# A change to a kernel

A Trainium2 kernel in raw Bass. Each change is traced through the code before it is run; then its result is given, and at the end why.

## The inputs

From the reference program:

~~~python
D_MODEL = 1024
BATCH = 1
SEQ = 512
DEPTH = 1
HGRN_KDIM = 128
HGRN_VDIM = 128
HGRN_HEADS = D_MODEL // HGRN_KDIM
HGRN_WIDTH = HGRN_HEADS * HGRN_KDIM
GLA_CHUNK = 64
SG_CHUNK = 128
SG_GROUP_CH = 128
SG_GROUPS = D_MODEL // SG_GROUP_CH
SG_WIDTH = SG_GROUPS * SG_GROUP_CH
IN_SPLITS = (HGRN_WIDTH, HGRN_WIDTH, HGRN_WIDTH, HGRN_WIDTH, HGRN_WIDTH,
             SG_WIDTH, SG_WIDTH, SG_WIDTH, D_MODEL, D_MODEL)
IN_WIDTH = 5 * HGRN_WIDTH + 3 * SG_WIDTH + 2 * D_MODEL
RMS_EPS = 1e-6
LN_EPS = 1e-5
LB_FLOOR = 1e-20
DEPTH_2 = 2
GRID_W = 64
CTX_LEN = 256
N_MIXERS = 2
BLK = 128
WINDOW = 128
ROPE_BASE = 10000.0
EPS = 1e-6
NEG_INF = -1e30
A_HEADS = 16
A_KV_HEADS = 4
A_GROUP = A_HEADS // A_KV_HEADS
A_HEAD_DIM = 64
A_WIDTH = A_HEADS * A_HEAD_DIM
A_KV_WIDTH = A_KV_HEADS * A_HEAD_DIM
A_IN = A_WIDTH + 2 * A_KV_WIDTH + A_WIDTH
B_HEADS = 16
B_NOPE = 64
B_ROPE = 32
B_V = 64
B_Q_RANK = 256
B_KV_RANK = 128
B_WIDTH = B_HEADS * B_V
_drawn_inputs = setup_inputs
def setup_inputs(seed=0):
    out = dict(first_inputs(seed))
    for name, value in second_inputs(seed + 1).items():
        if name != "x":
            out[name + "_2"] = value
    return out
def setup_inputs(seed=0):
    import zlib
    import numpy as np
    out = dict(_drawn_inputs(seed))
    spreads = {}
    factors = {'gnorm_w': 3.68,
     'ln_w': 5.623,
     'ln_b': 8.0,
     'b_s': 3.073,
     'norm_g_0_2': 8.0,
     'ada_b_0_2': 3.962,
     'a_sinks_0_2': 8.0,
     'norm_g_1_2': 8.0,
     'ada_b_1_2': 5.299,
     'b_q_norm_1_2': 8.0,
     'b_kv_norm_1_2': 8.0}
    for name, (base, spread) in spreads.items():
        noise = np.random.default_rng([zlib.crc32(name.encode()), seed]).standard_normal(out[name].shape)
        drawn = base * np.exp(spread * noise) if base else spread * noise
        out[name] = __import__('jax').numpy.asarray(drawn.astype(out[name].dtype))
    for name, factor in factors.items():
        out[name] = (out[name] * factor).astype(out[name].dtype)
    return out
~~~

## The kernel

This version passes the check below. Parts that the changes do not touch are left out, as marked.

~~~python
import concourse.bass as bass
from concourse import mybir
from contextlib import ExitStack
F32 = mybir.dt.float32
F32R = mybir.dt.float32r
U8 = mybir.dt.uint8
ACT = mybir.ActivationFunctionType
ALU = mybir.AluOpType
AX = mybir.AxisListType
P = 128
D = 1024
KT = D // P
S = 512
NT = S // P
C = 256
HEADS = 8
PAIRS = HEADS // 2
GCH = 8
STRIP = 256
# ... lines 20 to 24 left out
HEAD_STRIPS = ("q", "v", "ff", "ada", "ada", "fb", "i", "ada", "ada", "ga")
GATE_STRIPS = ("u|gb", "u|gb")
# ... lines 27 to 38 stand in the diff
B_QK = B_NOPE + B_ROPE
ALL = C + S
# ... lines 41 to 44 left out
class Phase:
    def __init__(self, before, iters, strips, counted=True):
        self.iters, self.strips = iters, strips
        self.split = [i for i, s in enumerate(strips) if s != "ada"]
        self.n0 = before.n0 + before.iters * len(before.strips) if before else 0
        self.k0 = before.k0 + before.iters * len(before.split) if before else 0
        self.a0 = before.a0 + before.iters * (len(before.strips) - len(before.split)) if before else 0
        self.per = 2 * len(self.split) if counted else 0
        self.t0 = before.t0 + before.iters * before.per if before else 0
        assert len(strips) % 2 == 0 and len(self.split) % 2 == 0
        self.last = before.strips[-2:] if before else ()
    def n(self, it, s):
        return len(self.strips) * it + (self.n0 + s)
    def k(self, it, s):
        return len(self.split) * it + (self.k0 + sum(i < s for i in self.split))
    def t(self, it, s):
        return self.per * it + (self.t0 + 2 * sum(i < s for i in self.split) * (self.per > 0))
    def w(self, s):
        return sum(i < s for i in self.split) % 2
    def j(self, s):
        return sum(i < s and i not in self.split for i in range(len(self.strips)))
# ... lines 66 to 71 stand in the diff
        place = {"at": (nc.sbuf_base + 63) // 64 * 64}
        def at(name, shape, dtype, offset):
            return nc.alloc_sbuf_tensor_at(name, shape, dtype, offset=offset)
        def region(nbytes):
            start = place["at"]
            place["at"] += (nbytes + 31) // 32 * 32
            assert place["at"] <= nc.sbuf_usable_end, place["at"] - nc.sbuf_usable_end
            return start
        KB = 1024
        r_raw, r_w = region(16 * KB), region(32 * KB)
        r_h, r_ya, r_yb = region(32 * KB), region(32 * KB), region(32 * KB)
        raw = at("raw", [P, 2, 2048], F32, r_raw)
# ... lines 84 to 95 left out
        a_diag = at("a_diag", [P, 2, NT, P], F32, r_ya + 16 * KB)
        a_128 = at("a_128", [P, 2, NT, P], F32, r_ya + 20 * KB)
# ... lines 98 to 104 stand in the diff
        f_b = at("f_b", [P, 2, S], F32, r_yb + 24 * KB)
        k_two = at("k_two", [P, 2, S], F32, r_yb + 24 * KB)
        k_sum = at("k_sum", [P, 2, S], F32, r_yb + 28 * KB)
        tot_a = at("tot_a", [P, 2, S], F32, r_yb + 28 * KB)
        r_vs = region(16 * KB)
        r_y = region(16 * KB)
        r_tmp = region(8 * KB)
        r_s = region(20 * KB)
# ... lines 113 to 199 left out
        kv_st = at("kv_st", [P, 3, NT + NC], F32, r_masks + 288)
        fw2 = at("fw2", [P, KT + 1], F32, r_masks + 384)
# ... lines 202 to 208 stand in the diff
        masks = at("masks", [P, 7, P], U8, r_masks)
        masks_f = at("masks_f", [P, 7, P], F32, r_ya)
        vec_rows = at("vec_rows", [P, P], F32, r_tmp)
        vec = at("vec", [P, P], F32, region(512))
# ... lines 213 to 218 left out
        VROWS = rows
        N_CONST = 16 * (3 + len(ROW))
# ... lines 221 to 231 stand in the diff
        c_sig = at("c_sig", [P, 2, KT], F32, region(64))
        r_gms = region(64)
        g_ms = at("g_ms", [P, 2, 2 * NT], F32, r_gms)
        x0_st = at("x0_st", [P, 3, NT], F32, r_gms)
# ... lines 236 to 243 stand in the diff
        v_stat = at("v_stat", [P, NT, 2], F32, r_mv)
        v_rstd = at("v_rstd", [P, NT], F32, r_mv + 32)
        ln_rows = at("ln_rows", [P, P], F32, r_tmp + 512)
        ln_cols = at("ln_cols", [P, 2 * GCH], F32, r_mv + 64)
        sink8 = at("sink8", [P, A_HEADS], F32, region(64))
        mods = at("mods", [P, 2, KT], F32, region(64))
        ps = ctx.enter_context(nc.psum_tensor("ps", [P, 8, S], F32))
        def sem(name):
            return ctx.enter_context(nc.semaphore(name))
        s_raw = [sem("s_raw0"), sem("s_raw1")]
        s_hi = sem("s_hi")
        s_lo = sem("s_lo")
        s_proj = sem("s_proj")
        s_ada = sem("s_ada")
        s_adasb = sem("s_adasb")
        s_adasum = sem("s_adasum")
        s_adaev = sem("s_adaev")
# ... lines 261 to 267 left out
        s_setup = sem("s_setup")
        s_lbx = sem("s_lbx")
        s_x = [sem(f"s_xin{n}") for n in range(NT)]
        s_aw = s_x[0:2]
# ... lines 272 to 301 left out
        s_wsum = sem("s_wsum")
        s_mix = sem("s_mix")
        s_yb = sem("s_yb")
# ... lines 305 to 404 left out
        w_in = t["w_in"][0, :, :].rearrange("(k p) n -> p k n", p=P)
        IN = {n: i * D for i, n in enumerate(
            ("q", "ff", "fb", "i", "ga", "u", "v", "gb", "ma", "mb"))}
        ada0 = t["ada_w_0_2"].rearrange("(k p) n -> p k n", p=P)
        ada1 = t["ada_w_1_2"].rearrange("(k p) n -> p k n", p=P)
# ... lines 410 to 417 stand in the diff
        a_kv = Phase(a_q, 1, ("k", "v"))
        a_g = Phase(a_kv, 2, ("g", "g"))
        a_out = Phase(a_g, 2, ("o", "o"))
        b_in = Phase(a_out, 1, ("cq", "kv"))
        b_g = Phase(b_in, 2, ("g", "g"))
        b_v = Phase(b_g, 1, ("v", "v"), counted=False)
# ... lines 424 to 429 stand in the diff
            return list(range(NC)) + (list(range(max(i - 1, NC), min(i + 2, NC + NT))) if i >= NC else [])
        QUADS = [(g, i) for g in range(A_KV) for i in range(NC + NT)]
        BLOCKS = [[(g, b) for b in quad_blocks(i)] for g, i in QUADS]
        FIRST = [sum(len(b) for b in BLOCKS[:x]) for x in range(A_QUADS + 1)]
# ... lines 434 to 441 left out
        def k_of(a, slot, n=STRIP):
            return a[:, slot, 0:KT * n].rearrange("p (k n) -> p k n", k=KT)
# ... lines 444 to 449 left out
        def _(sp):
            sp.dma_start(ident[:, :], t["ident"]).then_inc(s_const, 16)
            for n in range(NT):
                sp.dma_start(x_tok[:, n, :], t["x"][0, n * P:(n + 1) * P, :]).then_inc(s_x[n], 16)
            sp.dma_start(k_of(raw, 0), w_in[:, :, IN[HEAD_STRIPS[0]]:IN[HEAD_STRIPS[0]] + STRIP]).then_inc(s_raw[0], 32)
            for name in tuple(ROW)[5:]:
                sp.dma_start(vec_rows[ROW[name][0]:sum(ROW[name]), :], vector(name)).then_inc(s_const, 16)
# ... lines 457 to 479 stand in the diff
            sp.dma_start(bs_all[:, :, :].rearrange("p g t -> p (g t)"), t["b_s"].rearrange("o g t -> o (g t)").partition_broadcast(P)).then_inc(s_lnp, 16)
            for it in range(1, PAIRS):
                heads_it(it)
            for it in range(gates.iters):
# ... lines 484 to 487 left out
            def merge_it(it):
                c = it * STRIP
                for s, kind in enumerate(MERGE_STRIPS):
                    if kind in ("ma", "mb"):
                        src = w_in[:, :, bass.ds(c + IN[kind], STRIP)]
                    else:
                        src = (wpa if kind == "pa" else wpb)[:, :, bass.ds(c, STRIP)]
# ... lines 495 to 505 stand in the diff
            sp.dma_start(x_again[:, :, :], t["x"][0, :, :].rearrange("(n p) d -> p n d", p=P)).then_inc(s_x2, 16)
            for it in range(1, merge.iters):
                merge_it(it)
            for it in range(outs.iters):
                for s in range(2):
                    load(outs, it, s, [(k_of(raw, s % 2), w_out[:, :, (2 * it + s) * STRIP:(2 * it + s + 1) * STRIP])])
                    if not (it or s):
                        sp.wait_ge(s_proj, merge.t(merge.iters - 1, MERGE_STRIPS.index("pa")) + 2)
                        sp.dma_start(c_tok[:, :, :], t["ctx_2"][0, :, :].rearrange("(n p) d -> p n d", p=P)).then_inc(s_in2, 16)
            sp.wait_ge(s_xt, 2 * KT)
            sp.dma_start(cos_a[:, :], t["cos_a"]).then_inc(s_taba, 16)
            sp.dma_start(sin_a[:, :], t["sin_a"]).then_inc(s_taba, 16)
            sp.dma_start(sink8[:, :], t["a_sinks_0_2"].partition_broadcast(P)).then_inc(s_taba, 16)
# ... lines 519 to 527 left out
            sp.wait_ge(s_free, a_g.t0)
            sp.dma_start(mask_a[:, :], t["mask_a"]).then_inc(s_mska, 16)
# ... lines 530 to 532 left out
            for g in range(1, A_KV):
                if g == 2:
                    sp.wait_ge(s_asc, 4 * (NC + NT))
# ... lines 536 to 555 left out
            for m in range(B_HEADS // 2):
                if m >= 2:
                    sp.wait_ge(s_lo, b_up.k0 + m - 1)
                src = uq[:, :, 2 * m * B_QK:(2 * m + 2) * B_QK].rearrange("p k (h c) -> p k h c", h=2)
# ... lines 560 to 571 left out
        def _(act):
            def hi(ph, it, s, used=None, c=slice(0, 2 * D)):
# ... lines 574 to 579 left out
                nc.scalar.activation(w_hi[:, ph.w(s), c], raw[:, s % 2, c], ACT.Copy).then_inc(s_hi, 1)
            act.wait_ge(s_ones, 1)
            nc.scalar.activation(x0_st[:, 2, :], ones[:, 0:NT], ACT.Sqrt).then_inc(s_warm, 1)
            for n, name in enumerate(("ln_w", "ln_b")):
                act.dma_start(ln_rows[n * GCH:(n + 1) * GCH, :], t[name].rearrange("a b -> (a b)").rearrange("(k p) -> k p", p=P)).then_inc(s_const, 16)
            for name in tuple(ROW)[:5]:
                act.dma_start(vec_rows[ROW[name][0]:sum(ROW[name]), :], vector(name)).then_inc(s_const, 16)
            def hi_half(n):
                c = slice(n * D, (n + 1) * D)
                nc.scalar.activation(w_hi[:, 0, c], raw[:, 0, c], ACT.Copy).then_inc((s_hi0, s_hi)[n], 1)
# ... lines 590 to 597 left out
            for n in range(2, NT):
                nc.scalar.activation(x_tok[:, n, :], x_tok[:, n, :], ACT.Copy, scale=x0_st[:, 2, n:n + 1]).then_inc(s_xsa, 1)
# ... lines 600 to 603 left out
            for k in range(KT):
                act.wait_ge(s_xt, k + 1)
                nc.scalar.activation(h_hi[:, k, :], ps[:, k, :], ACT.Copy, scale=cols("norm_w")[:, k:k + 1]).then_inc(s_hh, 1)
            def set_up():
                act.wait_ge(s_wst, 1)
                nc.scalar.activation(wsT[:, :, :].rearrange("p g s -> p (g s)"), ps[:, 4:6, :].rearrange("p a s -> p (a s)"), ACT.Copy).then_inc(s_wst, 1)
                nc.scalar.activation(c_sig[:, :, :], c_raw, ACT.Sigmoid).then_inc(s_setup, 1)
# ... lines 611 to 622 stand in the diff
                    if kind == "ada":
                        continue
                    x = heads.split.index(s)
                    if x + 1 < NSPLIT_H:
                        hi(heads, it, heads.split[x + 1])
                    else:
                        hi(heads, it + 1, 0)
                    for j in range(2):
# ... lines 631 to 633 left out
                        act.wait_ge(s_proj, heads.t(it, s) + j + 1)
                        bank, a, b = ps[:, j, :], tmp[:, 2 * j, :], tmp[:, 2 * j + 1, :]
                        if kind != "i" and not (first and s == 0):
                            act.wait_ge(s_free, heads.t(it, s) + j - 1)
                        if kind == "v":
                            nc.scalar.activation(a, bank, ACT.Square).then_inc(s_sig, 1)
# ... lines 640 to 643 left out
                        elif kind in ("ff", "fb"):
                            nc.scalar.activation(a, bank, ACT.Sigmoid)
                            nc.scalar.activation(b, bank, ACT.Sigmoid, scale=-1.0).then_inc(s_sig, 1)
                        elif kind in ("q", "ga"):
# ... lines 648 to 660 stand in the diff
            def side_of(dst, src, b, side):
                d, x = [flat(a).rearrange("p (n a b) -> p n a b", a=2, b=b)[:, :, side, :] for a in (dst, src)]
                return nc.scalar.activation(d, x, ACT.Copy)
# ... lines 664 to 672 left out
            def gla_act(g, tt):
                if tt == 0:
                    act.wait_ge(s_ks, g + 1)
                    act.wait_ge(s_y, g + 1)
                    nc.scalar.activation(kb[:, :, :], kb_new[:, :, :], ACT.Copy).then_inc(s_kcopy, 1)
# ... lines 678 to 681 left out
                    nc.scalar.activation(a_diag[:, :, :, :].rearrange("p h n s -> p (h n s)"),
                                         ps[:, 2:4, :].rearrange("p a s -> p (a s)"), ACT.Copy).then_inc(s_gcp_act, 1)
                if tt == 7:
                    act.wait_ge(s_gla, 13 * g + 9)
                    nc.scalar.activation(a_128[:, :, :, :].rearrange("p h n s -> p (h n s)"),
                                         ps[:, 2:4, :].rearrange("p a s -> p (a s)"), ACT.Copy).then_inc(s_gcp_act, 1)
                if tt == 8:
                    act.wait_ge(s_gla, 13 * g + 10)
                    nc.scalar.activation(a_256[:, :, :, :].rearrange("p h n s -> p (h n s)"),
                                         ps[:, 2:6, :].rearrange("p a s -> p (a s)"), ACT.Copy).then_inc(s_gcp_act, 1)
# ... lines 692 to 707 left out
            for g in range(GCH):
                it, s = g // 2, g % 2
                for j in range(2):
# ... lines 711 to 729 left out
                    else:
                        act.wait_ge(s_free, gates.t(it, s))
# ... lines 732 to 735 left out
            def merge_act(it):
                for s, kind in enumerate(MERGE_STRIPS):
# ... lines 738 to 744 left out
                    if it == 0 and kind == "ma":
                        act.wait_ge(s_y, PAIRS + 1)
                        for k in range(KT):
                            nc.scalar.activation(ya_hi[:, k, :], y_a[:, k, :], ACT.Copy).then_inc(s_yah, 1)
                    if it == 0 and kind == "mb":
                        act.wait_ge(s_ybl, GCH)
                    for j in range(2):
                        if kind in ("ma", "mb"):
                            act.wait_ge(s_proj, merge.t(it, s) + j + 1)
# ... lines 754 to 762 stand in the diff
                for k in tiles:
                    act.wait_ge(s_m, k // 2 + 1)
                    nc.scalar.activation(h_hi[:, k, :], merged[:, k, :], ACT.Copy).then_inc(s_mh, 1)
            act.wait_ge(s_proj, merge.t(merge.iters - 1, merge.split[1]) + 2)
# ... lines 767 to 773 stand in the diff
                if k == 3:
                    merged_hi(KT - 2, KT - 1)
            hi(outs, 0, 1)
            hi(outs, 1, 0)
            for k in range(KT):
                act.wait_ge(s_ct, k + 1)
                nc.scalar.activation(xcT[:, k, :], ps[:, 6 + k % 2, 0:C], ACT.Copy).then_inc(s_ctx, 1)
# ... lines 781 to 786 left out
            def mod_hi(i, k, n, high, layer, o):
                shift = ada[:, 48 * layer + 2 * k + o:48 * layer + 2 * k + o + 1]
                src, scale = tmp[:, 2 + i % 2, 0:n], mods[:, o, k:k + 1]
# ... lines 790 to 794 left out
                nc.scalar.activation(high, src, ACT.Identity, scale=scale, bias=shift).then_inc(s_mhi, 1)
# ... lines 796 to 833 left out
            def a_stage(g, piece):
# ... lines 835 to 838 left out
                else:
                    half = piece - 1
# ... lines 841 to 1009 left out
            for n in range(NT):
                half = out_tok[:, n, 0:S]
                nc.scalar.activation(half, half, ACT.Copy, scale=f_inv[:, 2, n:n + 1]).then_inc(s_fe[0], 1)
        @block.gpsimd
        def _(pool):
# ... lines 1015 to 1064 left out
            def strips(*phases):
# ... lines 1066 to 1157 left out
        def _(dve):
# ... lines 1159 to 1201 left out
            def gla_double(g, l):
# ... lines 1203 to 1207 left out
                else:
                    src = tot_a if l % 2 == 0 else tot_b
# ... lines 1210 to 1230 left out
            def gla_keep(g, l):
                bank = 2 + 2 * (l % 2)
                v.copy_predicated(a_diag[:, :, :, :].rearrange("p h n s -> p (h n) s"),
                                  masks[:, l - 1, :].unsqueeze(1).to_broadcast([P, 2 * NT, P]),
                                  ps[:, bank:bank + 2, :].rearrange("p a (n s) -> p (a n) s", s=P)).then_inc(s_gcp_dve, 1)
# ... lines 1236 to 1240 left out
            def gla_out(g):
                dve.wait_ge(s_gla, 13 * g + 13)
                gate = y_a[:, bass.ds(2 * g, 2), :]
                v.scalar_tensor_tensor(kb[:, :, :], ps[:, 4:6, :], cols("gnorm_w"), gate, ALU.mult, ALU.mult).then_inc(s_gcp_dve, 1)
# ... lines 1245 to 1250 stand in the diff
                for x, s in enumerate(heads.split):
                    kind = HEAD_STRIPS[s]
                    for j in range(2):
                        tt = 2 * x + j
                        if not first:
# ... lines 1256 to 1268 left out
                        bank, a, b = ps[:, j, :], tmp[:, 2 * j, :], tmp[:, 2 * j + 1, :]
# ... lines 1270 to 1274 left out
                        elif kind == "ga":
                            sig += 1
                            dve.wait_ge(s_sig, sig)
                            v.tensor_tensor(y_a[:, bass.ds(2 * it + j, 1), :], bank, a, ALU.mult).then_inc(s_free, 1)
                        elif kind == "v":
# ... lines 1280 to 1283 left out
                            v.tensor_tensor(b, b, bank, ALU.mult).then_inc(s_pre, 1)
                            sig += 1
                            dve.wait_ge(s_sig, sig)
                            v.tensor_tensor(vs[:, 2 * j:2 * j + 2, bass.ds(it * STRIP, STRIP)],
                                            bank.rearrange("p (n c) -> p n c", c=STRIP),
                                            a.rearrange("p (n c) -> p n c", c=STRIP), ALU.mult).then_inc(s_free, 1)
                            dve.wait_ge(s_free, heads.t(it, s) + j + 1)
                            for n in range(2 * j, 2 * j + 2):
                                v.bn_stats(v_bn[:, n, bass.ds(6 * it, 6)], vs[:, n, bass.ds(it * STRIP, STRIP)])
                        elif kind == "i":
                            dve.wait_ge(s_proj, heads.t(it, s) + j + 1)
                            v.tensor_copy(v_tok[:, 2 * j:2 * j + 2, :],
                                          bank.rearrange("p (n c) -> p n c", c=STRIP)).then_inc(s_free, 1)
                        else:
                            sig += 1
                            d, f, k = (0, f_f, kf_new) if kind == "ff" else (1, f_b, kb_new)
                            dve.wait_ge(s_sig, sig)
# ... lines 1301 to 1306 stand in the diff
                        dve.wait_ge(s_free, heads.t(it, s) + 2)
                        v.tensor_tensor(k_sum[:, :, :], kf_new[:, :, :], kb_new[:, :, :], ALU.add).then_inc(s_ks, 1)
                assert isinstance(sig, int) is False or sig == 12 * it + 12, sig
# ... lines 1310 to 1326 left out
            def combine(g):
# ... lines 1328 to 1333 left out
                dve.wait_ge(s_free, gates.t0 + 2 * g + 2)
                v.tensor_tensor(tmp[:, 3, :], tmp[:, 3, :], u_g[:, :], ALU.mult).then_inc(s_yb, 1)
# ... lines 1336 to 1346 left out
            def offsets():
                dve.wait_ge(s_lnp, 16)
                dve.wait_ge(s_wsum, 2)
# ... lines 1350 to 1353 left out
            dve.wait_ge(s_free, gates.t0)
            for g in range(GCH):
                for j in range(2):
# ... lines 1357 to 1363 left out
                    if j == 0:
# ... lines 1365 to 1372 left out
                        if g:
                            dve.wait_ge(s_yb, g)
                        v.tensor_tensor(u_g[:, :], tmp[:, 0, :], ps[:, 0, :], ALU.mult).then_inc(s_free, 1)
                    else:
                        dve.wait_ge(s_sigg, 3 * g + 3)
                        link(v.tensor_tensor(tmp[:, 2, :], tmp[:, 2, :], ps[:, 1, :], ALU.mult))
# ... lines 1379 to 1401 stand in the diff
                        col = bass.ds(2 * it + j, 1)
                        if x < 2:
                            dve.wait_ge(s_sigm, 4 * it + 2 * x + j + 1)
                            dve.wait_ge(s_free, merge.t(it, s) + j)
                            dve.sem_inc(s_free, 1)
                        elif x == 2:
                            dve.wait_ge(s_proj, merge.t(it, s) + j + 1)
                            v.tensor_tensor(merged[:, col, :], ps[:, j, :], tmp[:, j, :], ALU.mult).then_inc(s_free, 1)
                        else:
                            dve.wait_ge(s_proj, merge.t(it, s) + j + 1)
# ... lines 1412 to 1414 left out
                            if j:
# ... lines 1416 to 1422 stand in the diff
            def residual(tiles):
# ... lines 1424 to 1517 left out
            for it in range(a_q.iters):
                for s in range(2):
                    for j in range(2):
# ... lines 1521 to 1523 left out
                        src = ps[:, 4, j * C:(j + 1) * C] if m in (2, 3) else ps[:, 2 * j + 1, 0:C]
# ... lines 1525 to 1535 left out
            for j in range(2):
                dve.wait_ge(s_proj, a_kv.t(0, 1) + j + 1)
                dst = va[:, NC:NC + NT, :] if j == 0 else va[:, 0:NC, :]
                src = ps[:, 2 * j:2 * j + (2, 1)[j], :].rearrange("p a s -> p (a s)").rearrange("p (n c) -> p n c", c=STRIP)
# ... lines 1540 to 1557 left out
            def a_max(x, h):
# ... lines 1559 to 1564 left out
                src = ps[:, 2 * (u % 2):2 * (u % 2) + 2, :].rearrange("p a s -> p (a s)")[:, 0:n]
# ... lines 1566 to 1584 left out
            def a_done(x):
# ... lines 1586 to 1589 left out
                bank = ps[:, 6 + x % 2, :].rearrange("p (a m q) -> p a m q", a=2, m=2)
# ... lines 1591 to 1714 left out
            def b_max(x, u):
# ... lines 1716 to 1719 left out
                src = ps[:, 2 * (n % 2):2 * (n % 2) + 2, :].rearrange("p a s -> p (a s)")[:, 0:ALL]
# ... lines 1721 to 1764 left out
        def _(pe):
# ... lines 1766 to 1796 left out
            def weight_sums():
                pe.wait_ge(s_wst, 2)
                for a in range(2):
                    last = mm(ps[:, 4 + a, :], ones[:, :], wsT[:, 4 * a:4 * a + 4, :].rearrange("p g s -> p (g s)"), start=True, stop=True)
                last.then_inc(s_wsum, 1)
# ... lines 1802 to 1824 left out
            def ada_strip(ph, it, s, bank):
                a = ph.a(it, s)
                pe.wait_ge(s_raw[s % 2], 16 * ph.n(it, s) + 32 - 16 * (s % 2))
# ... lines 1828 to 1843 stand in the diff
                    pe.wait_ge(s_ks, g + 1)
                    pe.wait_ge(s_y, g + 1)
# ... lines 1846 to 1904 left out
            def head_tiles(it, first):
                for s, kind in enumerate(HEAD_STRIPS):
                    if kind == "ada":
                        continue
                    for j in range(2):
                        tt = 2 * heads.split.index(s) + j
                        if first and tt == 0:
                            first_tile()
                            turn_weights()
                        else:
                            project(heads, it, s, j, kind in ("v", "i"))
                        if not first:
# ... lines 1917 to 1928 stand in the diff
                head_tiles(it, False)
            def mix(g):
# ... lines 1931 to 1937 stand in the diff
                    last = mm(ps[:, 7, n * P:(n + 1) * P], vs[:, n, g * P:(g + 1) * P], wsT[:, g, :], start=True, stop=True)
                last.then_inc(s_mix, 1)
            for g in range(GCH):
# ... lines 1941 to 1951 left out
            for it in range(0, merge.iters):
                for s, kind in enumerate(MERGE_STRIPS):
                    if kind == "ada":
                        continue
                    for j in range(2):
                        x_hi, x_lo = {"pa": (ya_hi, ya_lo), "pb": (yb_hi, yb_lo)}.get(kind, (h_hi, h_lo))
# ... lines 1958 to 1972 stand in the diff
                    pe.wait_ge(s_xe, k - 3)
# ... lines 1974 to 1976 left out
            def spread(bank, c, roots):
                for n, r in enumerate(roots):
# ... lines 1979 to 1985 left out
            pe.wait_ge(s_adaev, 24)
# ... lines 1987 to 2032 left out
            def half(j, n=P):
# ... lines 2034 to 2306 left out
            def f_turn(k):
# ... lines 2308 to 2310 left out
                for n in range(NT):
                    bank = 2 + n if k < NT else (6, 7, 2, 3)[n]
# ... lines 2313 to 2338 left out
    def rotary(dim, heads, ahead=0):
# ... lines 2340 to 2370 left out
~~~

## The check

Each version is built for the chip and then run in the instruction-level simulator with its race detector on. The run must end, and the outputs must be finite and agree with the reference within bounds. A version can fail by a data race, a semaphore race, a deadlock, NaN or inf, wrong values, a read of memory that it has not written, or a refusal by the build. The simulator fills memory that was never written with NaN and refuses most reads of bytes that still belong to an earlier tile. The race detector takes semaphore waits and drains, with what follows from them, as order. Queue order serves between TensorE's matmuls and transposes, except in the row-tile case below; on another engine it does not order a compute instruction's write after an earlier compute instruction's read, whatever the distance. It also counts as data races, when nothing orders them, two engines on one PSUM bank and 32-partition quadrant, reads included; two matmuls from different row tiles of one tiling mode into one bank and quadrant; and two Pool instructions in which different Q7 cores both read or both write the same 16 partitions, the cores being counted from each operand's start partition. A wait on an engine's compute instruction covers its earlier compute instructions. Most reads of SBUF or PSUM bytes last written under another tensor's name are refused, padding included.

## Change 1, to the kernel above

~~~diff
--- before.py
+++ after.py
@@ -27,12 +27,14 @@
 MERGE_STRIPS = ("ma", "mb", "pa", "pb")
 GATE_SLOT = (0, 1, None, 2, 3, None, 4, 5, None, 6, 7, None, 8, 9, 10, 11)
 HEAD_ADA, HEAD_SUM = {(1, 1): 3, (2, 0): 4, (5, 0): 7, (6, 0): 8}, {(2, 0): 3, (2, 1): 4, (5, 1): 7, (6, 1): 8}
-MERGE_ADA = {(0, 6): (0, 0), (0, 7): (0, 1), (1, 1): (1, 0), (1, 2): (1, 1), (1, 3): (2, 0), (1, 4): (2, 1), (1, 5): (3, 0),
-             (1, 6): (3, 1), (2, 1): (4, 0), (2, 2): (4, 1), (2, 3): (5, 0), (2, 4): (5, 1), (2, 5): (6, 0), (2, 6): (6, 1),
-             (3, 1): (7, 0), (3, 2): (7, 1)}
-MERGE_SUM = {(1, 1): 0, (1, 4): 1, (1, 6): 2, (2, 0): 3, (2, 4): 4, (2, 6): 5, (3, 0): 6, (3, 4): 7}
-MERGE_LOAD = {(1, 0): 0, (1, 1): 1, (1, 2): 2, (2, 0): 3, (2, 1): 4, (2, 2): 5, (3, 0): 6, (3, 1): 7}
-N_ADA = 8
+N_FIRST, N_HEAD, N_ADA = 5, 17, 24
+FIRST_ADA = {2: (0,), 3: (1,), 4: (2,), 5: (3,), 6: (4,), 7: (5,), 8: (6,), 9: (7,), 10: (8, 9)}
+FIRST_SUM = {(0, 5): 0, (0, 7): 1, (0, 9): 2, (0, 10): 3, (1, 0): 4}
+FIRST_LOAD = {(0, 2): (0, 1), (0, 6): (2, 3), (0, 9): (4, 5), (1, 0): (6, 7), (1, 1): (8, 9)}
+MERGE_ADA = {(0, 6): 34, (0, 7): 35, (1, 1): 36, (1, 2): 37, (1, 3): 38, (1, 4): 39, (1, 5): 40, (1, 6): 41, (2, 1): 42,
+             (2, 2): 43, (2, 3): 44, (2, 4): 45, (2, 5): 46, (2, 6): 47}
+MERGE_SUM = {(1, 1): 17, (1, 4): 18, (1, 6): 19, (2, 0): 20, (2, 4): 21, (2, 6): 22, (3, 0): 23}
+MERGE_LOAD = {(1, 0): 17, (1, 1): 18, (1, 2): 19, (2, 0): 20, (2, 1): 21, (2, 2): 22, (3, 0): 23}
 OUT_STRIPS = ("o", "o")
 A_HEADS, A_KV, A_HD, A_GROUP = 16, 4, 64, 4
 B_HEADS, B_NOPE, B_ROPE, B_V, B_QR, B_KVR = 16, 64, 32, 64, 256, 128
@@ -66,6 +68,11 @@
     def a(self, it, s):
         m = len(self.strips) - len(self.split)
         return m * it + (self.a0 + sum(i < s and i not in self.split for i in range(len(self.strips))))
+class Heads(Phase):
+    def n(self, it, s):
+        return self.split.index(s) if it == 0 else len(self.split) + len(self.strips) * (it - 1) + s
+    def a(self, it, s):
+        return N_FIRST + 4 * (it - 1) + self.j(s)
 def block_kernel(nc, t):
     ctx = ExitStack()
     with ctx:
@@ -98,7 +105,6 @@
         a_256 = at("a_256", [P, 2, NT, 2 * P], F32, r_ya + 24 * KB)
         q_new = at("q_new", [P, 2, S], F32, r_yb)
         kf_new = at("kf_new", [P, 2, S], F32, r_yb + 4 * KB)
-        v_bn = at("v_bn", [P, NT, 6 * PAIRS], F32, r_yb + 8 * KB)
         ws_sum = at("ws_sum", [P, GCH, P], F32, r_yb + 12 * KB)
         kb_new = at("kb_new", [P, 2, S], F32, r_yb + 16 * KB)
         f_f = at("f_f", [P, 2, S], F32, r_yb + 20 * KB)
@@ -202,7 +208,6 @@
         out_tok = at("out_tok", [P, NT, D], F32, r_yb)
         f_g = at("f_g", [P, KT, S], F32, r_s)
         f_sum = at("f_sum", [P, S], F32, r_tmp + 4 * KB)
-        f_inv = at("f_inv", [P, 3, NT], F32, region(64))
         x_again = at("x_again", [P, NT, D], F32, r_s)
         x1T = xT
         ones = at("ones", [P, P], F32, region(512))
@@ -221,11 +226,11 @@
         def cols(name):
             a, n = ROW[name]
             return vec[:, a:a + n]
-        lb_raw = at("lb_raw", [P, 2, HEADS], F32, region(64))
-        lb_exp = at("lb_exp", [P, 2, HEADS], F32, region(64))
-        lb_sum = at("lb_sum", [P, 2, HEADS], F32, region(64))
-        lb_soft = at("lb_soft", [P, 2, HEADS], F32, region(64))
-        lb = at("lb", [P, 2, HEADS], F32, region(64))
+        r_lb = region(384)
+        lb_raw, lb_exp, lb_sum, lb_soft, lb = [at(n, [P, 2, HEADS], F32, r_lb + 64 * i) for i, n in enumerate(
+            ("lb_raw", "lb_exp", "lb_sum", "lb_soft", "lb"))]
+        v_bn = at("v_bn", [P, NT, 6 * PAIRS], F32, r_lb)
+        f_inv = at("f_inv", [P, 3, NT], F32, r_lb + 320)
         lb_floor = at("lb_floor", [P, 2, HEADS], F32, region(64))
         lb_rest = at("lb_rest", [P, 2, HEADS], F32, region(64))
         ada = at("ada", [P, 96], F32, region(384))
@@ -236,8 +241,9 @@
         c_raw = cols("c_2").tensor[:, ROW["c_2"][0]:ROW["c_2"][0] + 16].rearrange("p (o k) -> p o k", o=2)
         cT = at("cT", [P, 2 * KT + 32], F32, region(192))
         ada_sb = [at(f"ada_sb{n}", [P, STRIP], F32, b) for n, b in enumerate((r_s + 10 * KB,))]
-        ada_w = at("ada_w", [P, 2, 2048], F32, r_y)
-        ada_acc = at("ada_acc", [P, 2, STRIP], F32, r_s + 16 * KB)
+        ada_half_w = [at(f"ada_half{n}", [P, KT // 2, STRIP], F32, b) for n, b in enumerate((r_s + 4 * KB, r_yb + 8 * KB))]
+        ada_strip_w = at("ada_strip", [P, 2, 2048], F32, r_y)
+        ada_acc = [at(f"ada_acc{n}", [P, 2, STRIP], F32, r_s + b * KB) for n, b in enumerate((10, 16))]
         def ada_mid(ph, it, s):
             return ada_sb[0]
         pick2 = at("pick2", [P, 2], F32, region(32))
@@ -410,8 +416,9 @@
         wpa = t["w_proj_a"][0, :, :].rearrange("(k p) n -> p k n", p=P)
         wpb = t["w_proj_b"][0, :, :].rearrange("(k p) n -> p k n", p=P)
         w_out = t["w_out"][0, :, :].rearrange("(k p) n -> p k n", p=P)
-        heads = Phase(None, PAIRS, HEAD_STRIPS)
+        heads = Heads(None, PAIRS, HEAD_STRIPS)
         gates = Phase(heads, GCH // 2, GATE_STRIPS)
+        gates.n0 = heads.n(PAIRS, 0)
         merge = Phase(gates, KT // 2, MERGE_STRIPS)
         outs = Phase(merge, KT // 4, OUT_STRIPS)
         a_q = Phase(outs, 2, ("q", "q"))
@@ -424,6 +431,8 @@
         b_up = Phase(b_v, B_HEADS // 4, ("up", "up"), counted=False)
         b_out = Phase(b_up, 2, ("o", "o"))
         b_out.n0 -= B_HEADS // 2
+        def ada_count(n):
+            return 16 * min(n + 1, N_FIRST) + max(0, min(n + 1, N_HEAD) - N_FIRST) + 16 * max(0, n + 1 - N_HEAD)
         def flat(x):
             return x[:, :, :].rearrange("p h s -> p (h s)")
         def quad_blocks(i):
@@ -457,23 +466,28 @@
             def load(ph, it, s, src):
                 n = ph.n(it, s)
                 if s >= 2 or ph.last or not (isinstance(it, int) and it == 0):
-                    kinds = (tuple(ph.strips[s - 2:s]) if s >= 2 else
-                             tuple(ph.strips[-2:] if not (isinstance(it, int) and it == 0) else ph.last)[s:] + tuple(ph.strips[:s]))
-                    splits = sum(k != "ada" for k in kinds)
-                    if kinds[0] == "ada":
-                        sp.wait_ge(s_ada, ph.a(it, s) - (2 - splits) + 1)
+                    kinds = ph.strips[s - 2:s] if s >= 2 else ((ph.strips if it else ph.last)[-2:] + ph.strips)[s:s + 2]
+                    splits = 2 if ph is heads and (it == 0 or it == 1 and s < 2) else sum(k != "ada" for k in kinds)
+                    if splits < 2 and kinds[0] == "ada":
+                        sp.wait_ge(s_ada, ada_count(ph.a(it, s) - (2 - splits)))
                     else:
                         sp.wait_ge(s_lo, ph.k(it, s) - splits + 1)
                 for dst, part in src:
                     sp.dma_start(dst, part).then_inc(s_raw[s % 2], 16 * (2 // len(src)))
+            def ada_cols(n):
+                return (ada0 if n < 12 else ada1)[:, :, n % 12 * STRIP:(n % 12 + 1) * STRIP]
             def heads_it(it, s0=0):
                 for s, kind in list(enumerate(HEAD_STRIPS))[s0:]:
                     if kind == "ada":
-                        n = heads.a(it, s)
-                        src = (ada0 if n < 12 else ada1)[:, :, n % 12 * STRIP:(n % 12 + 1) * STRIP]
-                    else:
-                        src = w_in[:, :, it * STRIP + IN[kind]:(it + 1) * STRIP + IN[kind]]
-                    load(heads, it, s, [(k_of(raw, s % 2), src)])
+                        if it:
+                            load(heads, it, s, [(k_of(raw, s % 2), ada_cols(heads.a(it, s)))])
+                        continue
+                    load(heads, it, s, [(k_of(raw, s % 2), w_in[:, :, it * STRIP + IN[kind]:(it + 1) * STRIP + IN[kind]])])
+                    for i in FIRST_LOAD.get((it, s), ()):
+                        h = i % 2
+                        if i >= 2:
+                            sp.wait_ge(s_ada, 8 * (i - 1))
+                        sp.dma_start(ada_half_w[h][:, :, :], ada_cols(i // 2)[:, h * KT // 2:(h + 1) * KT // 2, :]).then_inc(s_aw[h], 16)
             sp.dma_start(wsT[:, :, :], t["w_s"][0, :, :, :].rearrange("g t s -> t g s")).then_inc(s_ws, 16)
             sp.dma_start(masks_f[:, :, :], t["masks"].rearrange("l p s -> p l s")).then_inc(s_mskf, 16)
             heads_it(0, 1)
@@ -495,11 +509,11 @@
                     load(merge, it, s, [(k_of(raw, s % 2), src)])
                     if (it, s) in MERGE_LOAD:
                         n = MERGE_LOAD[it, s]
-                        if n == 0:
+                        if n == N_HEAD:
                             sp.wait_ge(s_yal, KT)
-                        if n >= 2:
-                            sp.wait_ge(s_ada, merge.a0 + 16 * (n - 1))
-                        sp.dma_start(k_of(ada_w, n % 2), ada1[:, :, (4 + n) * STRIP:(5 + n) * STRIP]).then_inc(s_aw[n % 2], 16)
+                        if n >= N_HEAD + 2:
+                            sp.wait_ge(s_ada, ada_count(n - 2))
+                        sp.dma_start(k_of(ada_strip_w, n % 2), ada_cols(n)).then_inc(s_aw[n % 2], 16)
             merge_it(0)
             sp.wait_ge(s_yb, GCH)
             sp.wait_ge(s_mix, GCH)
@@ -611,12 +625,11 @@
                 act.wait_ge(s_lbx, 1)
                 nc.scalar.activation(lb_exp[:, :, :], lb_raw[:, :, :], ACT.Exp).then_inc(s_lbx, 1)
             def ada_part(ph, it, s, bank):
-                act.wait_ge(s_ada, ph.a(it, s) + 1)
+                act.wait_ge(s_ada, ada_count(ph.a(it, s)))
                 nc.scalar.activation(ada_mid(ph, it, s)[:, :], ps[:, bank, 0:STRIP], ACT.Copy).then_inc(s_adasb, 1)
-            def ada_out(ph, it, s, bank):
-                act.wait_ge(s_adasum, ph.a(it, s) + 1)
-                nc.scalar.activation(ada[:, bass.ds(4 * ph.a(it, s), 4)], ps[:, bank, STRIP:STRIP + 4],
-                                     ACT.Copy).then_inc(s_adaev, 1)
+            def ada_out(n, bank):
+                act.wait_ge(s_adasum, n + 1)
+                nc.scalar.activation(ada[:, 4 * n:4 * n + 4], ps[:, bank, STRIP:STRIP + 4], ACT.Copy).then_inc(s_adaev, 1)
             def head_tiles(it, first):
                 sig = 13 * it
                 for s, kind in enumerate(HEAD_STRIPS):
@@ -648,13 +661,15 @@
                             nc.scalar.activation(a, bank, ACT.Sigmoid).then_inc(s_sig, 1)
                         if not first and kind != "v":
                             gla_keys(it - 1, tt)
-                        if (s, j) in HEAD_SUM:
-                            ada_out(heads, it, HEAD_SUM[s, j], 6 + heads.j(HEAD_SUM[s, j]) % 2)
-                        if (s, j) in HEAD_ADA:
-                            if first and s == 1:
-                                act.wait_ge(s_wsum, 1)
-                                nc.scalar.activation(ws_sum[:, :, :].rearrange("p g s -> p (g s)"), ps[:, 4:6, :].rearrange("p a s -> p (a s)"),
-                                                     ACT.Copy).then_inc(s_wsum, 1)
+                        if (it, tt) in FIRST_SUM:
+                            ada_out(FIRST_SUM[it, tt], 7)
+                        if first and tt == 3:
+                            act.wait_ge(s_wsum, 1)
+                            nc.scalar.activation(ws_sum[:, :, :].rearrange("p g s -> p (g s)"), ps[:, 4:6, :].rearrange("p a s -> p (a s)"),
+                                                 ACT.Copy).then_inc(s_wsum, 1)
+                        if not first and (s, j) in HEAD_SUM:
+                            ada_out(heads.a(it, HEAD_SUM[s, j]), 6 + heads.j(HEAD_SUM[s, j]) % 2)
+                        if not first and (s, j) in HEAD_ADA:
                             ada_part(heads, it, HEAD_ADA[s, j], 6 + heads.j(HEAD_ADA[s, j]) % 2)
                     if first and s == 0:
                         set_up()
@@ -754,9 +769,7 @@
                             act.wait_ge(s_free, merge.t(it, s) + j - 1)
                             nc.scalar.activation(tmp[:, 2 * x + j, :], ps[:, j, :], ACT.Sigmoid).then_inc(s_sigm, 1)
                         if (it, 2 * s + j) in MERGE_SUM:
-                            a = merge.a0 + MERGE_SUM[it, 2 * s + j]
-                            act.wait_ge(s_adasum, a + 1)
-                            nc.scalar.activation(ada[:, 4 * a:4 * a + 4], ps[:, 7, STRIP:STRIP + 4], ACT.Copy).then_inc(s_adaev, 1)
+                            ada_out(MERGE_SUM[it, 2 * s + j], 7)
             for it in range(0, merge.iters):
                 merge_act(it)
             def merged_hi(*tiles):
@@ -767,7 +780,7 @@
             merged_hi(*range(KT - 2))
             hi(outs, 0, 0)
             act.wait_ge(s_yal, KT)
-            act.wait_ge(s_ada, merge.a0 + 16 * N_ADA)
+            act.wait_ge(s_ada, ada_count(N_ADA - 1))
             for k in range(KT):
                 act.wait_ge(s_xt, KT + k + 1)
                 nc.scalar.activation(xT[:, k, :], ps[:, 2 + k % 4, :], ACT.Copy).then_inc(s_xe, 1)
@@ -1245,6 +1258,31 @@
                 dve.wait_ge(s_gcp_dve, 9 * g + 9)
                 v.tensor_tensor(gate, ps[:, 2:4, :], kb[:, :, :], ALU.mult).then_inc(s_y, 1)
                 dve.wait_ge(s_y, g + 2)
+            def ada_half(i):
+                n, half = i // 2, i % 2
+                if n < N_FIRST:
+                    dve.wait_ge(s_aw[half], 16 * (n + 2))
+                    w, acc = ada_half_w[half], ada_acc[0]
+                else:
+                    dve.wait_ge(s_aw[n % 2], 16 * (N_FIRST + (n - N_HEAD) // 2 + 2))
+                    w, acc = k_of(ada_strip_w, n % 2)[:, half * KT // 2:(half + 1) * KT // 2, :], ada_acc[1]
+                if i == 0:
+                    dve.wait_ge(s_setup, 2)
+                if i == 2 * N_HEAD:
+                    dve.wait_ge(s_adaev, n)
+                for x in range(KT // 2):
+                    k = half * KT // 2 + x
+                    if k == KT - 1 and n:
+                        dve.wait_ge(s_adasum, n)
+                    for o in range(2):
+                        part, c = ps[:, 6, o * STRIP:(o + 1) * STRIP], cT[:, 2 * k + o:2 * k + o + 1]
+                        if n or k:
+                            dve.wait_ge(s_ada, ada_count(n) - 16 + 2 * k + o - 1)
+                        if k == 0:
+                            v.tensor_scalar(part, w[:, x, :], c, None, ALU.mult).then_inc(s_ada, 1)
+                        else:
+                            v.scalar_tensor_tensor(part if k < KT - 1 else acc[:, o, :], w[:, x, :], c, part,
+                                                   ALU.mult, ALU.add).then_inc(s_ada, 1)
             def head_tiles(it, first):
                 g = it - 1
                 sig = 12 * it
@@ -1301,6 +1339,9 @@
                             col = bass.ds(2 * it + j, 1)
                             v.tensor_scalar(f[:, j, :], a, lb_rest[:, d, col], lb_floor[:, d, col], ALU.mult, ALU.add)
                             v.tensor_scalar(k[:, j, :], b, lb_rest[:, d, col], None, ALU.mult).then_inc(s_free, 1)
+                        if first:
+                            for i in FIRST_ADA.get(tt, ()):
+                                ada_half(i)
                     if first and s == 0:
                         set_up()
                     if kind == "fb":
@@ -1379,23 +1420,6 @@
                         v.tensor_tensor(u_g[:, :], u_g[:, :], tmp[:, 2, :], ALU.mult).then_inc(s_free, 1)
             combine(GCH - 1)
             base_m = chain["n"]
-            def ada_half(n, half):
-                dve.wait_ge(s_aw[n % 2], 16 * (n // 2 + 2))
-                if n == 0 and half == 0:
-                    dve.wait_ge(s_adaev, merge.a0)
-                w = k_of(ada_w, n % 2)
-                for k in range(half * KT // 2, (half + 1) * KT // 2):
-                    if k == KT - 1 and n:
-                        dve.wait_ge(s_adasum, merge.a0 + n)
-                    for o in range(2):
-                        part, c = ps[:, 6, o * STRIP:(o + 1) * STRIP], cT[:, 2 * k + o:2 * k + o + 1]
-                        if n or k:
-                            dve.wait_ge(s_ada, merge.a0 + 16 * n + 2 * k + o - 1)
-                        if k == 0:
-                            v.tensor_scalar(part, w[:, k, :], c, None, ALU.mult).then_inc(s_ada, 1)
-                        else:
-                            v.scalar_tensor_tensor(part if k < KT - 1 else ada_acc[:, o, :], w[:, k, :], c, part,
-                                                   ALU.mult, ALU.add).then_inc(s_ada, 1)
             def merge_dve(it):
                 for x, s in enumerate(merge.split):
                     for j in range(2):
@@ -1416,7 +1440,7 @@
                                 dve.wait_ge(s_free, merge.t(it, s) + 2)
                                 dve.sem_inc(s_m, 1)
                         if (it, 2 * x + j) in MERGE_ADA:
-                            ada_half(*MERGE_ADA[it, 2 * x + j])
+                            ada_half(MERGE_ADA[it, 2 * x + j])
             for it in range(0, merge.iters):
                 merge_dve(it)
             chain["n"] = base_m + 2 * merge.iters
@@ -1828,16 +1852,29 @@
                 free = a - 1 if ph is heads else a
                 if free > 0:
                     pe.wait_ge(s_adaev, free)
+                if a == N_FIRST:
+                    pe.wait_ge(s_ada, ada_count(a - 1))
                 w = k_of(raw, s % 2)
                 for k in range(KT):
                     q = k % 4 * 32
                     last = mm(ps[q:q + 32, bank, 0:STRIP], cT[:, 2 * k:2 * k + 32], w[:, k, :], start=(k < 4), stop=(k >= 4))
                 last.then_inc(s_ada, 1)
             def ada_sum(ph, it, s, bank):
-                pe.wait_ge(s_adasb, ph.a(it, s) + 1)
+                pe.wait_ge(s_adasb, ph.a(it, s) - N_FIRST + 1)
                 for m in range(2):
                     last = mm(ps[:, bank, STRIP + 2 * m:STRIP + 2 * m + 2], ada_mid(ph, it, s)[:, m * P:(m + 1) * P], pick2[:, :],
                               start=True, stop=True)
+                last.then_inc(s_adasum, 1)
+            def part_sum(n):
+                pe.wait_ge(s_ada, ada_count(n))
+                if n:
+                    pe.wait_ge(s_adaev, n)
+                if n == N_HEAD:
+                    pe.wait_ge(s_yb, GCH)
+                for m in range(2):
+                    for o in range(2):
+                        c = STRIP + 2 * m + o
+                        last = mm(ps[:, 7, c:c + 1], ada_acc[n >= N_HEAD][:, o, m * P:(m + 1) * P], ones[:, 0:1], start=True, stop=True)
                 last.then_inc(s_adasum, 1)
             def gla(g, step):
                 if step == 0:
@@ -1917,12 +1954,14 @@
                             if tt == 0:
                                 gla(it - 1, 0)
                             gla(it - 1, tt + 1)
-                        if (s, j) in HEAD_SUM:
+                        if (it, tt) in FIRST_SUM:
+                            part_sum(FIRST_SUM[it, tt])
+                        if first and tt == 3:
+                            weight_sums()
+                            pe.wait_ge(s_setup, 3)
+                        if not first and (s, j) in HEAD_SUM:
                             ada_sum(heads, it, HEAD_SUM[s, j], 6 + heads.j(HEAD_SUM[s, j]) % 2)
-                        if (s, j) in HEAD_ADA:
-                            if first and s == 1:
-                                weight_sums()
-                                pe.wait_ge(s_setup, 3)
+                        if not first and (s, j) in HEAD_ADA:
                             ada_strip(heads, it, HEAD_ADA[s, j], 6 + heads.j(HEAD_ADA[s, j]) % 2)
             head_tiles(0, True)
             for it in range(1, PAIRS):
@@ -1931,7 +1970,7 @@
                 if g == 0:
                     pe.wait_ge(s_vs, NT)
                     pe.wait_ge(s_wst, 2)
-                    pe.wait_ge(s_adaev, gates.a0)
+                    pe.wait_ge(s_adaev, N_HEAD)
                 else:
                     pe.wait_ge(s_yb, g)
                 for n in range(NT):
@@ -1958,15 +1997,7 @@
                         low = {"pa": (s_yal, 0), "pb": (s_ybl, 0)}.get(kind)
                         project(merge, it, s, j, False, x_hi, x_lo, ready=None if it or j else low)
                         if (it, 2 * s + j) in MERGE_SUM:
-                            n = MERGE_SUM[it, 2 * s + j]
-                            pe.wait_ge(s_ada, merge.a0 + 16 * (n + 1))
-                            pe.wait_ge(s_yb, GCH)
-                            pe.wait_ge(s_adaev, merge.a0 + n)
-                            for m in range(2):
-                                for o in range(2):
-                                    c = STRIP + 2 * m + o
-                                    last = mm(ps[:, 7, c:c + 1], ada_acc[:, o, m * P:(m + 1) * P], ones[:, 0:1], start=True, stop=True)
-                            last.then_inc(s_adasum, 1)
+                            part_sum(MERGE_SUM[it, 2 * s + j])
             pe.wait_ge(s_x2, 16)
             for k in range(KT):
                 if k >= 4:
~~~

### Trace

1. Hunks in order.
- Constants: `N_FIRST, N_HEAD, N_ADA = 5, 17, 24`; FIRST_ADA/SUM/LOAD added; MERGE tables renumbered to absolute strips.
- `Heads(Phase)`: own `n` and `a`.
- `v_bn` moves from r_yb+8K to `r_lb`, over the five lb tensors; `f_inv` to r_lb+320.
- `ada_half_w` at r_s+4K and r_yb+8K (4 KiB each); `ada_acc` pair at r_s+10K and r_s+16K (2 KiB each); `ada_sb[0]` also at r_s+10K.
- `gates.n0` override; `ada_count`.
- SP: load waits, ada strips of it 0 replaced by half loads on `s_aw`.
- ACT: `ada_part`, `ada_out`, FIRST_SUM, ws_sum copy at tt 3.
- DVE: `ada_half(i)` in bank 6, called by head and merge.
- PE: `ada_strip`, `ada_sum`, `part_sum` into bank 7.

2. Counts. HEAD_STRIPS has 10 entries, split = [0,1,2,5,6,9], four ada. it 0 has no raw ada strips, so n(0,s)=0..5; n(1,0)=6+0=6, n(2,0)=16, n(4,0)=36. `gates.n0 = heads.n(4,0)` = 36; `merge` and later are built after that override, and `Phase(gates…)` uses before.n0. Ada: 5 + 12 = 17 = N_HEAD, then 7 in merge = 24. merge.a0 remains heads.a0+16 = 16 in Phase, but merge no longer uses it in printed lines. `ada_strip` and `part_sum` use absolute numbers.

3. Raw slot parity. The slot is `s % 2`; s for split: 0,1,2,5,6,9 gives slots 0,1,0,1,0,1, equal to n parity. `hi` at an omitted line waits on s_raw; the visible form is `16 * ph.n(it, s) + 32 - 16 * (s % 2)`. For n=1, slot 1: 16+32-16=32, right. For n=5, s=9: 80+16=96 = 3×32, right. n(1,0)=6: 128 = 4 loads in slot 0 (n=0,2,4,6), right. n(1,3)=9, slot 1: 144+16=160=5×32, right. Gates with n0=36: fine.

4. Load reuse waits. it 0, s=2: n unused; splits=2; waits s_lo ≥ k(0,2)-1 = 1: strip 0 split. s=5: k=3, waits 2: strip 1, slot 1, right. s=9: k=5, waits 4: strip index 3 (s=5), slot 1, right. it 1 s=0: kinds from strips[-2:] = ("ga" last, "ada" at 8); splits=2: s_lo ≥ 6-2+1=5: k index 4 (s=6), slot 0, right. it 1 s=1: k=7, waits 6: index 5, right. it 1 s=2: kinds strips[0:2], splits 2, k=8, waits 7, right. s=3 ada: kinds = ("v","ff"), splits 2, k(1,3)=9, waits 8: v's split, right. s=4: kinds ("ff","ada"), kinds[0] split, splits=1, k=9, waits 9: ff, right. s=5: kinds ("ada","ada"), splits 0: a(1,5)=5+0+j(5)=7; minus 2 = 5; ada_count(5)=16·5+1=81: strip a=5 done, right. s=6: kinds ("ada","fb"), splits 1: a(1,6)=7-1=6, ada_count 82, right. it 2 s=0: kinds (ada at 8, ga): a(2,0)=9, minus 1 = 8, the it 1 strip at s=8, a=8, right. Gates s=0: `ph.last` = ("ada","ga"), Phase.a for gates: a0=16, no ada in it, a=16... and old a0 = 4·4 = 16. Real last strip index is 16 (N_HEAD-1). splits=1: ada_count(16-1)=ada_count(15)=80+11=91.

5. Is that one short? heads.a for it 3, s=8: 5+4·2+3 = 16. The needed count for strip 16 is ada_count(16)=92. gates.a(0,0) = m·it + a0 + 0 with gates.m=0, a0 = before.a0 + iters·4 = 0+16 = 16; minus (2-1) gives 15, strip s=7. The load of gates (0,0) lands in slot 0, whose prior occupant is s=8 strip 16. So the wait is at strip 15 where 16 is required. Does the constructor differ? `self.a0 = before.a0 + before.iters * (len(before.strips) - len(before.split))` = 16; the diff overrides `gates.n0` but not `gates.a0`. Before the change strips were numbered 0..15, so 16-1=15 was the last; now the last is 16.

6. Does the gates load go through `load`? The gates loop on SP is at left-out lines, but `load`'s `ph.last` clause exists for exactly this, and gate strips "u|gb" with `len(src)` of 2 fit `16 * (2 // len(src))`. Another order could close it: the SP wait for anything later than strip 16's matmuls before gates. Printed SP lines before the gates loop: the `bs_all` DMA and then `heads_it(it)` for it 1 to 3; their waits stand in the diff. SP also executed heads_it(3) loads: last load it 3, s=9 waits: kinds strips[7:9] = ada, ada; splits 0; a(3,9)=5+8+4=17, minus 2 = 15: ada_count(15), strip s=7 (slot 1), right. So gates (0,0), slot 0, waits only on strip 15 again, adding nothing.

7. When does strip 16 read slot 0? HEAD_ADA (6,0): 8, so PE runs it after project of s=6, j=0; strip 7 (a=15) runs at (5,0), after fb j=0. Between them lie project fb j=1, ada_sum, project i j=0. So strip 16's eight matmuls read raw slot 0 well after s_ada reaches 91. SP then issues the gates load into slot 0. Is raw slot 0 loaded with strip 16 at that point? That load is earlier on SP and was issued after s=6's split, and its completion is not awaited by SP. The new DMA can write while the old DMA writes or PE reads: unordered write against read.

8. Timing: could other SP waits hold it? it 3 s=8 load waits: kinds ("i","ada") = splits 1, k(3,8)-0: s=6 split. So s=8's load starts once i's lo is done; the s=9 load then waits s_ada ≥ 91; then gates load waits the same. Nothing printed demands 92. Possibly the omitted lines in the bs_all/gates area hold a wait, such as one for r_y or x; `sp.dma_start(bs_all…)` runs on SP before heads 1, so not between. The gates loop body at four omitted lines contains the for s and load; whether a wait there covers strip 16 is unseen.

9. Merge load then: ph.last = gate strips, no ada, splits 2; k unaffected. merge.n0 = 36+8 = 44, consistent.

10. Remaining places. s_aw bases: s_x[0:2] each has 16 from x; half i=0 waits 16·2=32, right; head totals 5 each, then 16·(5+0+2)=112 for strip 17... (n-17)//2=0 with n%2=1: s_aw[1] = 16+80+16=112, right; n=18: s_aw[0] = 16·(5+0+2)=112, right.
FIRST_LOAD waits: i=2 needs `s_ada ≥ 8`, half 0 finished; right. `ada_half` chain waits on ada_count(n)-16+2k+o-1: for n=0, k=1, o=0: 1, right. Strip 17: ada_count(17)=80+12+16=108, minus 16 = 92, right; at k=0,o=0 it waits 91 only, but `s_adaev ≥ 17` also orders it.
Merge load n=17 waits s_yal, n=19 waits ada_count(17)=108, right. Bank 6 head strips by PE start at a=5 behind `ada_count(4)`=80, closed.

11. v_bn over lb_raw etc.: the first bn_stats is at "v" (tt 2,3) in it 0, after `set_up()` following s==0 on DVE. lb_soft and lb readers are in set_up, mostly omitted; DVE waits there are unseen. v_bn is 4·24·4 = 384 bytes, overlapping f_inv, which is used only at the end.

12. Weighing. The gates (0,0) load waits on 91 where the last head strip needs 92, on an `a0` that was not raised with the added strip. A DMA then overwrites raw slot 0 with no order to PE's reads by strip 16. The forecast is a data race; what could save it is an unseen wait in the omitted gates lines. The moved `v_bn` is a lesser doubt.

Verdict before the run: it fails with a data race (chance of passing: 14 in 100).

### Result

The version failed with a data race.

~~~text
RaceCondition: Single-core race (core 0)
WRITE(raw_49) without proper synchronization with prior op WRITE(raw_49) that updates s_raw0 to 576, but this WRITE only waited on s_raw0 >= 544. Both are SDMA packets (numbered per (queue, engine) ring, over the whole run, in the order their producers registered them): prior is packets on HWDGE queue of SP (qSPDynamicHW) engines 0,1,2,3,4,5,6,7,8,9,10,11,12,13,14,15 (#60 on engine 0); current is packets on HWDGE queue of SP (qSPDynamicHW) engines 0,1,2,3,4,5,6,7,8,9,10,11,12,13,14,15 (#62 on engine 0): same ring (engine 0), but no packet from #60 up to (not including) #62 carries DMB or WB, a [cut]
Prior Instruction I-325 :  SP DMACopy wait:S[s_lo]>=23 out=[dt.float32@raw_49_set:[[4096, 128], [256, 8], [1, 256]]] in=[dt.float32@in_ada_w_1_2_dram_set+1024:[[3072, 128], [393216, 8], [1, 256]]] queue=qSPDynamicHW mode=Copy oob_is_err=True cce_op=AluOpType.bypass single_packet=False ant_dge_precooked=True  update:S[s_raw0]+=32
Current Instruction I-329 :  SP DMACopy wait:S[s_ada]>=91 out=[dt.float32@raw_49_set:[[4096, 128], [256, 8], [1, 128]]] in=[dt.float32@in_w_in_dram_set+5120:[[10240, 128], [1310720, 8], [1, 128]]] queue=qSPDynamicHW mode=Copy oob_is_err=True cce_op=AluOpType.bypass single_packet=False ant_dge_precooked=True  update:S[s_raw0]+=16
~~~

## Trying a fix

Step 5 found it: `I-325` loads strip 16 (s_raw0 to 576), and gates (0,0), `I-329`, waits on 91 = ada_count(15), only covering strip 15; by the message SP had then waited on s_raw0 only to 544. `gates.a0` stayed 16; it must be `N_HEAD`, giving ada_count(16) = 92. The message is cut after "WB, a".

~~~diff
--- before.py
+++ after.py
@@ -420,4 +420,5 @@
         gates = Phase(heads, GCH // 2, GATE_STRIPS)
         gates.n0 = heads.n(PAIRS, 0)
+        gates.a0 = N_HEAD
         merge = Phase(gates, KT // 2, MERGE_STRIPS)
         outs = Phase(merge, KT // 4, OUT_STRIPS)
~~~

The first gates load now waits for `s_ada` at 92, the increment of strip 16's last matmul, which itself waited for that strip's raw load, so both the old write and the reads precede it. No wait cycle arises, as strip 16 needs nothing from gates. `merge.a0` becomes 17; no printed merge line depends on it, though a left-out one might. The moved `v_bn` and the merge halves, whose counts recount correctly, remain the risk. Chance of passing: 83 in 100.

The patched version passed the check.

The run confirms that the added start value cures the race and that the changed program ends with right outputs in the simulator; the patched version was not run on a chip. The first gates load now waits for strip 16's matmuls, which it needs. SP's loads behind it are held too, because SP issues in order; the second gates load goes into the other slot and does not itself need that wait. Nothing of the change is undone. The printed code shows no other place to mend. The moved `v_bn` and the new half strips passed only together.

## Why change 1 failed

A load into a reused `raw` slot has to wait for the last reader of that slot, which itself waited for the earlier load. Its place in SP's queue orders its writes neither after the earlier load's writes nor after PE's reads. The message reports the missing order between the two loads' writes. The Trainium skill's DMA page agrees that two DMAs on one queue are not ordered, so a chip could mix the strips' weights (not run). Before the change the strips ran 0 to 15, so a start value of 16 was right.

The trace in hindsight. The forecast was right. Steps 4, 5 and 7 decided it, and they hold. Step 7 names both write against write and write against read; the message names the first. Steps 6, 8 and 12 left open a wait in the gates loop's left-out lines, and the reported race settles that none there closes it. Step 3 leaned on a left-out raw wait in `hi`, and step 11 on a partly left-out `set_up`. The patched version keeps the moved `v_bn` and passes, so that doubt closes for the simulator.

To carry over. When a subclass renumbers a phase's strips, recompute every start value that the next phase derives from the old formula (here both `n0` and `a0`), and run its first reuse wait by hand.
